# Transformer block with modulation, sparse attention, pooling branch, merge and squared-ReLU MLP

A Trainium2 kernel in raw Bass, and a series of changes to it. Each change is traced through the code, then its result is given.

The kernel runs one block over 1024 tokens: a conditioning vector is turned into scale and shift, the input is normalised and transposed, and projections feed attention over compressed, selected and windowed keys beside a pooling branch. Gates merge both branches, and an output projection and a squared-ReLU MLP follow, each with a residual. Each engine has one instruction stream: the sync engine issues most loads, the scalar engine evicts PSUM and forms rounded high parts, the vector engine forms low parts by subtraction, Pool computes norms and rotary sums, and the tensor engine builds most split products from three matmuls (`three`). Buffers such as `raw`, `h_tmp`, `r_hi`, `x1` and the PSUM banks rotate over two to four slots. Explicit semaphores with hand-counted values order producers, consumers and slot reuse between engines.

## The inputs

The reference program's inputs, by name, type and shape:

~~~text
x: float32 [1, 1024, 1024]
c: float32 [1, 1024]
w_ada: float32 [1, 1024, 6144]
b_ada: float32 [1, 6144]
g_pre_mix: float32 [1, 1024]
g_post_mix: float32 [1, 1024]
w_in: float32 [1, 1024, 3864]
cmp_pe_k: float32 [1, 32, 64]
cmp_w1_k: float32 [1, 2048, 64]
cmp_w2_k: float32 [1, 64, 64]
cmp_pe_v: float32 [1, 32, 64]
cmp_w1_v: float32 [1, 2048, 64]
cmp_w2_v: float32 [1, 64, 64]
w_pool: float32 [1, 4, 128, 128]
pool_scale: float32 [1, 512]
w_br_nsa: float32 [1, 512, 1024]
w_br_pool: float32 [1, 512, 1024]
w_out: float32 [1, 1024, 1024]
g_pre_mlp: float32 [1, 1024]
g_post_mlp: float32 [1, 1024]
w_fc1: float32 [1, 1024, 4096]
w_fc2: float32 [1, 4096, 1024]
~~~

## The kernel

This version passes the check below. Parts that the changes do not touch are left out, as marked.

~~~python
import numpy as np
import concourse.bass as bass
from concourse import mybir
D_MODEL, SEQ, D_FF = 1024, 1024, 4096
N_HEADS, HEAD_DIM, KV_WIDTH = 8, 64, 128
CMP_BLOCK, CMP_STRIDE, WINDOW, SEL_BLOCK, SEL_TOPK = 32, 16, 512, 64, 16
POOL_SIZES = (2, 4, 8, 16)
POOL_WIDTH = 512
EPS = 1e-6
P = 128
KT = D_MODEL // P
TT = SEQ // P
CH = 512
N_CMP = (SEQ - CMP_BLOCK) // CMP_STRIDE + 1
NEG = -1e30
assert SEQ // SEL_BLOCK <= SEL_TOPK
C_Q, C_KC, C_VC, C_KS, C_VS, C_KW, C_VW, C_G, C_U, C_BR = 0, 512, 640, 768, 896, 1024, 1152, 1280, 1304, 1816
N_GATE = 3 * N_HEADS
WV_COLS = 2 * KV_WIDTH + N_GATE
FM_COLS = [C_KC, C_VC] + [C_Q + P * i for i in range(4)] + [C_KS, C_KW] + [C_U + P * i for i in range(4)] \
    + [C_BR + P * i for i in range(16)]
FM_ROPE = {0: 0, 2: 1, 3: 2, 4: 3, 5: 4, 6: 5, 7: 6}
Q_BLOCKS, K_BLOCKS = (2, 3, 4, 5), (6, 7)
N_FM = 12
N_BR = 16
UNITS = TT * N_HEADS // 2
STEPS = 5
SLOTS = 9
HALVES = 2 * N_BR
HALF_OF = dict(zip([i for i in range(UNITS + 1) if i not in (22, 25, 28, 30)], range(2, HALVES - 1)))
assert len(HALF_OF) == HALVES - 3
R_FM, R_MERGE, R_OUT, R_MLP = 0, N_FM + N_BR, N_FM + N_BR + KT, N_FM + N_BR + 2 * KT
A_MERGE, A_MLP = N_FM + N_BR, N_FM + N_BR + KT
def raw_dmas(r):
    return 2 if R_MERGE <= r < R_OUT else 1
def raw_count(r):
    return 16 * sum(raw_dmas(x) for x in range(r % 2, r + 1, 2))
def key_tiles(c):
    first = max(0, c - WINDOW // P)
    return [(0, j) for j in range(c + 1)] + [(1, j) for j in range(first, c + 1)] + [(2, 0)]
def n_banks(u):
    return (len(key_tiles(u // 4)) + 1) // 2
BANKS_BEFORE = [sum(n_banks(v) for v in range(u)) for u in range(UNITS + 1)]
def tp_slot(u, b):
    return b * 7 // n_banks(u)
def score_parts(c, branch):
    first = max(0, c - WINDOW // P) * P if branch else 0
    width = (c + 1) * P - first
    if width <= CH:
        return [(first, width, 0)]
    return [(first, width // 2, 0), (first + width // 2, width // 2, CH)]
def hybrid_block(nc, A, out):
    f32, f32r, bf16 = mybir.dt.float32, mybir.dt.float32r, mybir.dt.bfloat16
    ALU, ACT, AX = mybir.AluOpType, mybir.ActivationFunctionType, mybir.AxisListType
    def place(name, kb, shape, dt):
        pad = nc.sbuf_tensor(name + "_pad", [P, int(kb * 1024)], mybir.dt.uint8) if kb else None
        if pad:
            pad.__enter__()
        guard = nc.sbuf_tensor(name, shape, dt)
# ... lines 60 to 64 left out
    def sem(name):
        return nc.semaphore(name).__enter__()
    def full(t):
        return t.bitcast(f32)
# ... lines 69 to 125 left out
    PAD = 16
# ... lines 127 to 165 left out
    ps = nc.psum_tensor("ps", [P, 8, CH], f32).__enter__()
    q_dram = nc.dram_tensor("q_dram", (TT, P, N_HEADS, P), f32, kind="Internal").ap()
    pool_dram = nc.dram_tensor("pool_dram", (POOL_WIDTH, SEQ), f32, kind="Internal").ap()
    o_dram = nc.dram_tensor("o_dram", (N_HEADS * HEAD_DIM, SEQ), f32, kind="Internal").ap()
    g_dram = nc.dram_tensor("g_dram", (2, KT, 2, P, CH), f32, kind="Internal").ap()
    gt_dram = nc.dram_tensor("gt_dram", (2, D_MODEL), f32, kind="Internal").ap()
    x1_dram = nc.dram_tensor("x1_dram", (SEQ, D_MODEL), f32, kind="Internal").ap()
# ... lines 173 to 234 left out
    OUT_SLOT = (0, 1, 2, 3, 4, 5, 0, 1)
    MLP_SPLITS = ((), (), (2,), (3,), (4,), (5, 6), (7,), ())
    N_SMALL, CONSTS = 7, 12
    ROPES = 2 * len(FM_ROPE)
    K_DMAS, Q_DMAS = 8, 4
    def rope_out_count(i):
        return 16 * sum((Q_DMAS if j < 10 else K_DMAS) for j in range(2 + i % 2, i + 1, 2))
# ... lines 242 to 246 left out
    LOAD_AT = {n: ADD_AT[n - 4] + 2 if n >= 4 else 1 for n in range(4 * KT)}
    block = nc.Block().__enter__()
    @block.sync
    def _(sp):
        def load_raw(r, parts):
            if r >= 2:
                sp.wait_ge(lo_done, r - 1)
            for dst, s in parts:
                sp.dma_start(dst, s).then_inc(raw_in[r % 2], 16)
        def raw_k(r):
            return raw[:, r % 2, :].rearrange("p (k n) -> p k n", n=P)
        def load_fm(a):
            load_raw(R_FM + a, parts=((raw_k(R_FM + a), w_in_v[:, :, FM_COLS[a]:FM_COLS[a] + P]),))
        def ada_piece(n):
            if n >= 8:
                sp.wait_ge(ada_added, n - 7)
            k, part = n % KT, 1 - n // KT
            sp.dma_start(ada[:, n % 8, :], w_ada[k * P:(k + 1) * P, part * 1024:(part + 1) * 1024]) \
              .then_inc(ada_in[n % 8], 16)
# ... lines 266 to 273 left out
        for n in range(4, 16):
            ada_piece(n)
            if n in (5, 7, 9, 11):
                t = (n - 5) // 2
                sp.dma_start(xt[:, t, :], x_v[:, t, :]).then_inc(x_arr[t], 16)
        sp.dma_start(wv_raw[:, :, 0:P], w_in_v[:, :, C_VS:C_VS + P]).then_inc(wv_in, 16)
        sp.dma_start(wv_raw[:, :, P:WV_COLS], w_in_v[:, :, C_VW:C_VW + P + N_GATE]).then_inc(wv_in, 16)
        for t in range(4, TT):
            sp.wait_ge(x_arr[t % 4], 16)
# ... lines 283 to 296 left out
        def ada2_piece(n):
            if n < 4:
                sp.wait_ge(xt_mm, 2 * KT)
            else:
                sp.wait_ge(ada2_added, n - 3)
            k, part = n // 4, n % 4
            sp.dma_start(ada2[:, part, :], w_ada[k * P:(k + 1) * P, 2048 + part * 1024:3072 + part * 1024]) \
              .then_inc(ada2_in[part], 16)
        def rope_stores(a):
            for ch in range(2):
                i = 2 * FM_ROPE[a] + ch
                sp.wait_ge(rope_lo, i - 1)
                for part, kd in ((r_hi, k_hi), (r_lo, k_lo)):
                    for g in range(2):
                        src = full(part[64 * g:64 * g + 64, i % 2, :])
                        if a in K_BLOCKS:
                            for half in range(2):
                                sp.dma_start(full(kd[64 * half:64 * half + 64, 2 * (a - K_BLOCKS[0]) + g, ch * CH:(ch + 1) * CH]),
                                             src).then_inc(rope_out[i % 2], 16)
                        else:
                            row = 0 if part is r_hi else 64
                            sp.dma_start(q_dram[4 * ch:4 * ch + 4, row:row + 64, 2 * (a - Q_BLOCKS[0]) + g, :]
                                         .rearrange("c d q -> d c q"),
                                         src.rearrange("d (c q) -> d c q", q=P)).then_inc(rope_out[i % 2], 16)
        def cmp_load(kv):
            if kv:
                sp.wait_ge(cmp_mm, 1)
            else:
                sp.wait_ge(h_lo, 16)
            sp.dma_start(cw1[:, :, :], A["cmp_w1_v" if kv else "cmp_w1_k"][0]
                         .rearrange("(l p) j -> p l j", p=P)).then_inc(cw_in, 16)
            if kv:
                sp.wait_ge(fm_act, 4)
                sp.wait_ge(bk_made, 1)
            else:
                sp.wait_ge(rope_sum, 2)
                sp.wait_ge(v_mm, TT)
            src = vc_f if kv else kc_f
            for g in range(2):
                for odd in range(2):
                    sp.dma_start(bkx[64 * odd:64 * odd + 64, g, 0:SEQ - odd],
                                 src[64 * g:64 * g + 64, odd:SEQ]).then_inc(bkx_in, 16)
        def bias2():
            sp.wait_ge(acc_zero, 2)
            sp.dma_start(acc2[0:1, :, :], b_ada[:, 2048:6144].rearrange("a (f n) -> a f n", n=1024)) \
              .then_inc(acc_bias, 16)
        for a in range(N_FM):
            if a:
                load_fm(a + 1)
            if a == 1:
                bias2()
            if a == 3:
                cmp_load(0)
            if a == 6:
                cmp_load(1)
            if a - 2 in FM_ROPE and 0 < a - 2 < 6:
                rope_stores(a - 2)
            for n in range(4 * KT):
                if LOAD_AT[n] == a:
                    ada2_piece(n)
            if a == 8:
                for f, g in enumerate(("g_post_mix", "g_post_mlp")):
                    sp.wait_ge(ada2_added, 4 * KT)
                    sp.dma_start(ada2[0:1, f, :], A[g]).then_inc(gp_row_in, 16)
            if a == 9:
                sp.wait_ge(gt_row, 4)
                sp.dma_start(gt_dram.rearrange("(a f) n -> a f n", a=1), ada2[0:1, 0:2, :]).then_inc(gt_st, 16)
                sp.wait_ge(gt_st, 16)
                sp.wait_ge(mod2_mm, 1)
                rope_stores(6)
                rope_stores(7)
            if a == N_FM - 1:
                sp.wait_ge(rope_sum, ROPES)
                sp.wait_ge(rope_lo, ROPES - 2)
                sp.dma_start(wp_raw[:, :, :], A["w_pool"][0].rearrange("g c d -> c g d")).then_inc(wp_in, 16)
        def load_q(c):
            if c == 0:
                for s in range(2):
                    sp.wait_ge(rope_out[s], rope_out_count(ROPES - 2 + s))
                sp.wait_ge(bkx_in, 128)
            if c >= 2:
                sp.wait_ge(score_mm, STEPS * 4 * (c - 1))
            sp.dma_start(full(q_st[:, c % 2, :, :]), q_dram[c]).then_inc(q_in[c % 2], 16)
        load_q(0)
        load_q(1)
        for m in range(1, N_BR):
# ... lines 383 to 385 left out
        def merge_weights(q, b):
            r = R_MERGE + b
            sp.wait_ge(lo_done, 2 * q + (r - 1))
            cols = bass.ds(2 * P * q + b * P, P)
            sp.dma_start(raw_k(r)[:, 0:4, :], w_brp_v[:, :, cols]).then_inc(raw_in[r % 2], 16)
            sp.dma_start(raw_k(r)[:, 4:8, :], w_brn_v[:, :, cols]).then_inc(raw_in[r % 2], 16)
        def merge_gates(q, b, first=False):
            for ch in range(2):
                if not first:
                    sp.wait_ge(merge_ab, 4 * q + (2 * b + ch - 1))
                sp.dma_start(mg[:, ch, :, :], g_dram[:, bass.ds(2 * q + b, 1), ch, :, :]
                             .rearrange("h m p n -> p (h m) n")).then_inc(mg_in[ch], 16)
# ... lines 398 to 402 left out
        for i in range(4):
            sp.dma_start(op_raw[0][:, i, :], pool_dram[i * P:(i + 1) * P, :]).then_inc(op_in[i], 16)
        sp.wait_ge(pv_mm, BANKS_BEFORE[UNITS])
        for i in range(4):
            for v in (UNITS - 5 + i, UNITS - 4 + i):
                sp.wait_ge(o_st[v % 2], 16 * (v // 2 + 1))
            sp.wait_ge(op_in[i], 16)
            sp.dma_start(op_raw[1][:, i, :], o_dram[i * P:(i + 1) * P, :]).then_inc(op_in[i], 16)
        for s in range(2):
            sp.wait_ge(g_st[s], 16 * HALVES // 2)
# ... lines 413 to 457 left out
    def _(pool):
        def made(ins):
            made.n += 1
            ins.then_inc(consts_made, 1)
# ... lines 462 to 467 left out
        for t in (ident, ident_b):
            made(pool.affine_select(out=t[:, :], in_=t[:, :], compare_op=ALU.not_equal, fill=1.0,
                                    base=0, pattern=[[-1, P]], channel_multiplier=1))
        made(pool.affine_select(out=mask_diag[:, :], in_=mask_diag[:, :], compare_op=ALU.is_ge, fill=NEG,
                                base=0, pattern=[[-1, P]], channel_multiplier=1))
        made(pool.affine_select(out=mask_far[:, :], in_=mask_far[:, :], compare_op=ALU.is_gt, fill=NEG,
                                base=0, pattern=[[1, P]], channel_multiplier=-1))
        made(pool.affine_select(out=mask_cmp[:, :, :], in_=mask_cmp[:, :, :], compare_op=ALU.is_ge, fill=NEG,
                                base=1 - CMP_BLOCK, pattern=[[P, TT], [-CMP_STRIDE, 64]], channel_multiplier=1))
        assert made.n == CONSTS
        pool.memset(full(kc_hi[:, :, :]), 0.0).then_inc(cmp_zero, 1)
        pool.memset(full(kc_lo[:, :, :]), 0.0).then_inc(cmp_zero, 1)
        pool.memset(full(vc_st[:, :, :]), 0.0).then_inc(cmp_zero, 1)
        for ch in range(2):
            if ch:
                for i in range(4):
                    pool.wait_ge(wv_hi_s, i + 1)
                    pool.tensor_tensor(wv_lo[:, 2 * i:2 * i + 2, :], wv_raw[:, 2 * i:2 * i + 2, :],
                                       full(wv_hi[:, 2 * i:2 * i + 2, :]), ALU.subtract).then_inc(wv_lo_s, 1)
            sl = slice(4 * ch, 4 * ch + 4)
            pool.wait_ge(x_sq, 4 * ch + 4)
            pool.tensor_scalar(msq[:, sl], msq[:, sl], 1.0 / D_MODEL, EPS, ALU.mult, ALU.add).then_inc(x_ms, 1)
            pool.wait_ge(x_ms, ch + 1)
            pool.tensor_tensor(rstd[:, sl], msq[:, sl], half_neg, ALU.pow).then_inc(x_rstd, 1)
        pool.wait_ge(xt_mm, 2 * KT)
        pool.memset(acc2[:, :, :], 0.0).then_inc(acc_zero, 1)
        pool.wait_ge(cos_in, 32)
        for a, k in FM_ROPE.items():
            for ch in range(2):
                i, sl = 2 * k + ch, slice(ch * CH, (ch + 1) * CH)
                pool.wait_ge(fm_act, 2 * a + ch + 1)
                pool.tensor_tensor(r_sin[:, i % 2, :], r_swap[:, i % 2, :], sin[:, sl], ALU.mult).then_inc(rope_sin, 1)
                pool.wait_ge(rope_sin, i + 1)
                pool.wait_ge(rope_cos, i + 1)
# ... lines 502 to 508 left out
        def mix_store(g):
            for n in (2 * g, 2 * g + 1):
                pool.wait_ge(mix_out, n + 1)
                pool.dma_start(pool_dram[g * P:(g + 1) * P, (n % 2) * CH:(n % 2 + 1) * CH],
                               pm[:, n % 2, :]).then_inc(mix_st[n % 2], 16)
# ... lines 514 to 532 left out
        def gate_store(h):
            m = h // 2
            pool.wait_ge(gate_tanh, h + 1)
            pool.dma_start(g_dram[m // KT, m % KT, h % 2], g_out[:, h % 2, :]).then_inc(g_st[h % 2], 16)
        gate_store(0)
        gate_store(1)
        def guards(u, s):
            n, k = STEPS * u + s, 2 if s == 4 else 1
            pool.wait_ge(exp_done, n + 1)
            pool.tensor_scalar(ssum[:, n % 4, 0:k], ssum[:, n % 4, 0:k], 1e-30, None, ALU.max).then_inc(guard_done, 1)
        def split_gate_block(a):
            pool.wait_ge(lo_done, R_FM + a)
            pool.wait_ge(hi_done, R_FM + a + 1)
            pool.tensor_tensor(a_lo[:, a % 2, :], raw[:, (R_FM + a) % 2, :], full(a_hi[:, a % 2, :]),
                               ALU.subtract).then_inc(lo_done, 1)
        for it in range(UNITS + 1):
            half = HALF_OF.get(it)
# ... lines 550 to 571 left out
        def rstd_of(ms, sem_in, sem_ms, sem_out, t):
            pool.wait_ge(sem_in, t + 1)
            pool.tensor_scalar(ms, ms, 1.0 / D_MODEL, EPS, ALU.mult, ALU.add).then_inc(sem_ms, 1)
            pool.wait_ge(sem_ms, t + 1)
            pool.tensor_tensor(ms, ms, half_neg[:, 0:1], ALU.pow).then_inc(sem_out, 1)
        for t in range(TT):
            rstd_of(stat[:, t:t + 1], y_ms, y_scaled, y_rstd, t)
            rstd_of(stat[:, 8 + t:9 + t], x1_ms, x1_norm, x1_rstd, t)
            pool.dma_start(x1_v[:, t, :], x1[:, t % 2, :]).then_inc(x1_st[t % 2], 16)
        def squares(j):
            for n in range(8):
                pool.wait_ge(relu_done, 8 * j + (n + 1))
                pool.tensor_tensor(relu[:, n % 2, :], relu[:, n % 2, :], relu[:, n % 2, :], ALU.mult).then_inc(sq_done, 1)
        squares(0)
        with pool.Fori(1, D_FF // CH) as j:
# ... lines 587 to 592 left out
    def _(act):
        def split_hi(r, dst, free):
            act.wait_ge(raw_in[r % 2], raw_count(r))
            if free:
                act.wait_ge(*free)
            act.activation(dst, raw[:, r % 2, :], ACT.Copy).then_inc(hi_done, 1)
        def split_a(a):
            free = None
            if a >= 2:
                free = (fm_mm, 2 * a - 2) if a - 2 < N_FM else (gate_mm, 2 * (a - 2 - N_FM) + 2)
            split_hi(R_FM + a, a_hi[:, a % 2, :], free)
        act.wait_ge(c_in, 16)
        act.activation(silu_c, c_col, ACT.Tanh, scale=0.5).then_inc(silu_steps, 1)
        def square_x(t):
            act.wait_ge(x_arr[t % 4], 16 * (t // 4 + 1))
            if t:
                act.wait_ge(x_sq, t)
            act.activation(junk[:, :], xt[:, t, :], ACT.Square, accum_out=msq[:, t:t + 1]).then_inc(x_sq, 1)
        for t in range(4):
            square_x(t)
        def v_evict(t):
            b = 4 + t % 4
            act.wait_ge(v_mm, t + 1)
            act.activation(v_st[:, t, :, 0:64], ps[:, b, 0:256].rearrange("p (f d) -> p f d", d=64),
                           ACT.Copy).then_inc(v_hi, 1)
            act.activation(gates[:, t, :], ps[:, b, 256:WV_COLS], ACT.Tanh, scale=0.5).then_inc(v_hi, 1)
        def wv_split(i):
            act.activation(wv_hi[:, 2 * i:2 * i + 2, :], wv_raw[:, 2 * i:2 * i + 2, :], ACT.Copy).then_inc(wv_hi_s, 1)
        act.wait_ge(wv_in, 32)
        wv_split(0)
        act.wait_ge(mod_done, 2)
        for n in range(2 * KT):
            act.wait_ge(xt_mm, n + 1)
            if n >= 2:
                act.wait_ge(h_lo, n - 1)
            k = n % KT
            act.activation(h_tmp[:, n % 2, :], ps[:, n % 4, :], ACT.Identity, scale=scale[:, k:k + 1],
                           bias=shift[:, k:k + 1]).then_inc(h_made, 1)
            if n < 3:
                wv_split(n + 1)
            if 1 <= n < 5:
                square_x(n + 3)
            if 8 <= n < 12:
                v_evict(n - 8)
        split_a(0)
        split_a(1)
        for t in range(4, TT):
            v_evict(t)
        def rope_hi_part(i):
            act.wait_ge(rope_sum, i + 1)
            if i >= 4:
                act.wait_ge(rope_out[i % 2], rope_out_count(i - 2))
            act.activation(r_hi[:, i % 2, :], r_cos[:, i % 2, :], ACT.Copy).then_inc(rope_hi, 1)
        def fm_evict(a, ch):
            g = 2 * a + ch
            act.wait_ge(fm_mm, g + 1)
            bank, sl = g % 4, slice(ch * CH, (ch + 1) * CH)
# ... lines 650 to 657 left out
            elif a == 1:
                act.activation(vc_f[:, sl], ps[:, bank, :], ACT.Copy).then_inc(fm_act, 1)
            else:
                if ch == 0:
                    if a == 8:
                        act.wait_ge(pool_zero, 3)
                    else:
                        act.wait_ge(pooled_lo, a - 8)
                act.activation(pu[:, PAD + ch * CH:PAD + (ch + 1) * CH], ps[:, bank, :], ACT.Copy).then_inc(fm_act, 1)
        def gelu(kv):
            act.wait_ge(cmp_mm, kv + 1)
            act.activation(gelu_x[:, kv, :], ps[0:64, 6, P * kv:P * kv + 126], ACT.Copy).then_inc(gelu_c, 1)
            act.wait_ge(gelu_d, 5 * kv + 3)
            act.activation(gelu_t[:, kv, :], gelu_t[:, kv, :], ACT.Tanh, scale=float(np.sqrt(2 / np.pi))).then_inc(gelu_c, 1)
        def cmp_store():
            act.wait_ge(cmp_zero, 3)
            act.wait_ge(cmp2_mm, 2)
            for half in range(2):
                act.activation(kc_hi[64 * half:64 * half + 64, :, 0:N_CMP],
                               ps[0:64, 6, 256:382].rearrange("p (g n) -> p g n", g=2), ACT.Copy).then_inc(cmp_hi, 1)
            act.activation(vc_st[0:N_CMP, :, 0:64], ps[0:N_CMP, 6, 384:512].rearrange("p (g d) -> p g d", g=2),
                           ACT.Copy).then_inc(cmp_hi, 1)
        def pooled_hi_part(g):
            act.wait_ge(pooled, 2 * g + 2)
            if g:
                act.wait_ge(mix_mm, 2 * g)
            act.activation(pp_hi[:, :], ps_ab[(g + 1) % 2][:, PAD:], ACT.Copy).then_inc(pooled_hi, 1)
        def mix_evict(g):
            for ch in range(2):
                n = 2 * g + ch
                act.wait_ge(mix_mm, n + 1)
                if n >= 2:
                    act.wait_ge(mix_st[n % 2], 16 * (n // 2))
                act.activation(pm[:, n % 2, :], ps[:, 4 + n % 2, :], ACT.Copy, scale=pool_sc[:, g:g + 1]) \
                    .then_inc(mix_out, 1)
        for a in range(N_FM):
# ... lines 694 to 706 left out
            if a == 8:
                act.wait_ge(wp_in, 16)
                act.activation(wp_hi[:, :, :], wp_raw[:, :, :], ACT.Copy).then_inc(wp_hi_s, 1)
            if a >= 8:
                pooled_hi_part(a - 8)
            if a >= 9:
                mix_evict(a - 9)
        def gate_evict(h):
            act.wait_ge(gate_mm, h + 1)
            if h >= 2:
                act.wait_ge(g_st[h % 2], 16 * (h // 2))
            act.activation(g_out[:, h % 2, :], ps[:, 6 if h == 1 else 7, :], ACT.Tanh, scale=0.5).then_inc(gate_tanh, 1)
# ... lines 719 to 743 left out
        def transposed_hi(u, b):
            n = BANKS_BEFORE[u] + b
            act.wait_ge(tp_mm, n + 1)
            if n >= 3:
                act.wait_ge(pv_mm, n - 2)
            w = 256 * min(2, len(key_tiles(u // 4)) - 2 * b)
            act.activation(pt_hi[:, n % 3, 0:w], ps[:, 4 + n % 2, 0:w], ACT.Copy).then_inc(pthi, 1)
        def merge_w_hi(q, b, free):
            r = R_MERGE + b
            act.wait_ge(raw_in[r % 2], 32 * q + raw_count(r))
            act.wait_ge(*free)
            act.activation(a_hi[:, b, :], raw[:, r % 2, :], ACT.Copy).then_inc(hi_done, 1)
# ... lines 756 to 776 left out
        def out_w_hi(n):
            r, s = R_OUT + n, OUT_SLOT[n]
            act.wait_ge(raw_in[r % 2], raw_count(r))
            if 2 <= n < 6:
                act.wait_ge(merge_pool, KT)
            if n >= 6:
                act.wait_ge(y_mm, TT)
            act.activation(b_hi[s][:, :], raw[:, r % 2, :], ACT.Copy).then_inc(hi_done, 1)
# ... lines 785 to 827 left out
        def mlp_split(j, n, first=False):
            s = (R_MLP + n) % 2
            act.wait_ge(raw_in[s], 64 * j + raw_count(R_MLP + n))
            if n < 4:
                if first and n < 2:
                    act.wait_ge(merge_mm, 2 * KT - 2 + 2 * n)
                else:
                    act.wait_ge(fc1_mm, 8 * j + (-1, 0, 3, 4)[n])
                act.activation(a_hi[:, (A_MLP + n) % 2, :], raw[:, s, :], ACT.Copy).then_inc(hi_done, 1)
            else:
                if first:
                    act.wait_ge(y_mm, 2 * TT)
                else:
                    act.wait_ge(fc2_mm, 2 * TT * j)
                act.activation(b_hi[n - 4][:, :], raw[:, s, :], ACT.Copy).then_inc(hi_done, 1)
        for n in range(2, 6):
            out_w_hi(n)
# ... lines 845 to 848 left out
        def mlp(j, first=False):
# ... lines 850 to 852 left out
            for n in range(8):
# ... lines 854 to 862 left out
                act.wait_ge(sq_done, 8 * j + (n + 1))
                act.activation(hid_hi[:, m, ch * CH:(ch + 1) * CH], relu[:, n % 2, :], ACT.Copy).then_inc(hid_hi_s, 1)
        h2_evict(1)
        mlp(0, first=True)
        with act.Fori(1, D_FF // CH) as j:
            mlp(j)
        for t in range(TT):
            act.wait_ge(y2_added, 2 * TT * (D_FF // CH - 1) + 2 * t + 2)
            if t:
                act.wait_ge(f_ms, t)
            act.activation(junk3[:, :], y[:, t, :], ACT.Square, accum_out=stat[:, 16 + t:17 + t]).then_inc(f_ms, 1)
    @block.vector
    def _(dve):
        def split_lo(r, dst, hi, src=None):
            dve.wait_ge(hi_done, r + 1)
            dve.tensor_tensor(dst, raw[:, r % 2, :] if src is None else src, full(hi), ALU.subtract).then_inc(lo_done, 1)
        def split_a(a):
            split_lo(R_FM + a, a_lo[:, a % 2, :], a_hi[:, a % 2, :])
        dve.wait_ge(silu_steps, 1)
        dve.tensor_scalar(silu_c, silu_c, 0.5, 0.5, ALU.mult, ALU.add).then_inc(silu_steps, 1)
        dve.wait_ge(silu_steps, 2)
        dve.tensor_tensor(silu_c, silu_c, c_col, ALU.mult).then_inc(silu_steps, 1)
        dve.wait_ge(silu_steps, 3)
        dve.wait_ge(acc_bias, 16)
        def normalise_x(ch):
            dve.wait_ge(x_rstd, ch + 1)
            for t in range(4 * ch, 4 * ch + 4):
                dve.tensor_scalar(xt[:, t, :], xt[:, t, :], rstd[:, t:t + 1], None, ALU.mult).then_inc(x_norm, 1)
        for n in range(16):
            dve.wait_ge(ada_in[n % 8], 16 * (n // 8 + 1))
            if n % KT:
                dve.wait_ge(ada_added, n)
            k, part = n % KT, 1 - n // KT
            sl = slice(part * 1024, (part + 1) * 1024)
            dve.scalar_tensor_tensor(out=ada_acc[:, sl], in0=ada[:, n % 8, :], scalar=silu_c[:, k:k + 1],
                                     in1=ada_acc[:, sl], op0=ALU.mult, op1=ALU.add).then_inc(ada_added, 1)
            if n == 13:
                dve.wait_ge(mod_mm, 1)
                dve.wait_ge(g_pre_in, 16)
                dve.scalar_tensor_tensor(out=scale, in0=ps[:, 7, 8:16], scalar=1.0, in1=g_pre, op0=ALU.add,
                                         op1=ALU.mult).then_inc(mod_done, 1)
        normalise_x(0)
        dve.wait_ge(mod_mm, 2)
        dve.tensor_copy(shift, ps[:, 7, 0:8]).then_inc(mod_done, 1)
        def split_h(src, n, made, hi_s, lo_s):
            k, sl = n % KT, slice((n // KT) * CH, (n // KT + 1) * CH)
            dve.wait_ge(made, n + 1)
            dve.tensor_copy(act_hi[:, k, sl], src[:, n % 2, :]).then_inc(hi_s, 1)
            dve.wait_ge(hi_s, n + 1)
            dve.tensor_tensor(act_lo[:, k, sl], src[:, n % 2, :], full(act_hi[:, k, sl]), ALU.subtract).then_inc(lo_s, 1)
        def v_split(t):
            dve.wait_ge(v_hi, 2 * t + 2)
            dve.tensor_tensor(v_st[:, t, :, 64:128], ps[:, 4 + t % 4, 0:256].rearrange("p (f d) -> p f d", d=64),
                              full(v_st[:, t, :, 0:64]), ALU.subtract).then_inc(v_lo, 1)
        for n in range(2 * KT):
            split_h(h_tmp, n, h_made, h_hi, h_lo)
            if n == 7:
# ... lines 920 to 926 left out
        dve.wait_ge(v_hi, 2 * TT)
        dve.tensor_scalar(gates[:, :, :], gates[:, :, :], 0.5, 0.5, ALU.mult, ALU.add).then_inc(gates_done, 1)
        def rope_cos_part(a, ch):
            i, g = 2 * FM_ROPE[a] + ch, 2 * a + ch
# ... lines 931 to 940 left out
        def rope_lo_part(i):
            dve.wait_ge(rope_hi, i - 1)
            dve.tensor_tensor(r_lo[:, i % 2, :], r_cos[:, i % 2, :], full(r_hi[:, i % 2, :]), ALU.subtract) \
                .then_inc(rope_lo, 1)
# ... lines 945 to 954 left out
        def gelu(kv):
            x, t = gelu_x[:, kv, :], gelu_t[:, kv, :]
            n = 5 * kv
            dve.wait_ge(gelu_c, 2 * kv + 1)
            dve.tensor_tensor(t, x, x, ALU.mult).then_inc(gelu_d, 1)
            dve.wait_ge(gelu_d, n + 1)
            dve.tensor_scalar(t, t, 0.044715, 1.0, ALU.mult, ALU.add).then_inc(gelu_d, 1)
            dve.wait_ge(gelu_d, n + 2)
            dve.tensor_tensor(t, t, x, ALU.mult).then_inc(gelu_d, 1)
            dve.wait_ge(gelu_c, 2 * kv + 2)
            dve.scalar_tensor_tensor(out=t, in0=t, scalar=1.0, in1=x, op0=ALU.add, op1=ALU.mult).then_inc(gelu_d, 1)
            dve.wait_ge(gelu_d, n + 4)
            dve.tensor_scalar(t, t, 0.5, None, ALU.mult).then_inc(gelu_d, 1)
        def cmp_store():
            dve.wait_ge(cmp_hi, 3)
            for half in range(2):
                dve.tensor_tensor(kc_lo[64 * half:64 * half + 64, :, 0:N_CMP],
                                  ps[0:64, 6, 256:382].rearrange("p (g n) -> p g n", g=2),
                                  full(kc_hi[0:64, :, 0:N_CMP]), ALU.subtract).then_inc(cmp_lo, 1)
            dve.tensor_tensor(vc_st[0:N_CMP, :, 64:128], ps[0:N_CMP, 6, 384:512].rearrange("p (g d) -> p g d", g=2),
                              full(vc_st[0:N_CMP, :, 0:64]), ALU.subtract).then_inc(cmp_lo, 1)
        def pooled_part(g):
            w = POOL_SIZES[g]
            s, p = ps_ab[g % 2], ps_ab[(g + 1) % 2]
            dve.wait_ge(pool_add, sum(range(1, g + 2)))
            dve.tensor_tensor(s[:, PAD:PAD + w], s[:, PAD:PAD + w], inv_cnt[:, g, 0:w], ALU.mult).then_inc(pooled_w, 1)
            dve.scalar_tensor_tensor(out=p[:, PAD + w:], in0=s[:, PAD + w:], scalar=1.0 / w, in1=pu[:, PAD + w:],
                                     op0=ALU.mult, op1=ALU.subtract).then_inc(pooled, 1)
            dve.wait_ge(pooled_w, g + 1)
            dve.tensor_tensor(p[:, PAD:PAD + w], s[:, PAD:PAD + w], pu[:, PAD:PAD + w], ALU.subtract).then_inc(pooled, 1)
            dve.wait_ge(pooled_hi, g + 1)
            dve.tensor_tensor(pp_lo[:, :], p[:, PAD:], full(pp_hi[:, :]), ALU.subtract).then_inc(pooled_lo, 1)
# ... lines 987 to 995 left out
        def gt_rows(f):
            dve.wait_ge(gp_row_in, 32)
            for half in range(2):
                sl = slice(half * CH, (half + 1) * CH)
                dve.wait_ge(gt_mm, 2 * f + half + 1)
                dve.tensor_tensor(ada2[0:1, f, sl], ps[0:1, 4 + half, :], ada2[0:1, f, sl], ALU.mult).then_inc(gt_row, 1)
        def mod2_columns():
            dve.wait_ge(mod2_mm, 1)
            dve.tensor_copy(shift2, ps[:, 7, 0:8]).then_inc(mod2_done, 1)
            dve.scalar_tensor_tensor(out=scale2, in0=ps[:, 7, 8:16], scalar=1.0, in1=g_mlp, op0=ALU.add,
                                     op1=ALU.mult).then_inc(mod2_done, 1)
        for a in range(N_FM):
# ... lines 1008 to 1029 left out
            if a == 8:
                cmp_store()
                dve.wait_ge(wp_hi_s, 1)
                dve.tensor_tensor(wp_lo[:, :, :], wp_raw[:, :, :], full(wp_hi[:, :, :]), ALU.subtract).then_inc(wp_lo_s, 1)
            if a >= 8:
                pooled_part(a - 8)
        def transposed_lo(u, b):
            n = BANKS_BEFORE[u] + b
            dve.wait_ge(pthi, n + 1)
            w = 256 * min(2, len(key_tiles(u // 4)) - 2 * b)
            dve.tensor_tensor(pt_lo[:, n % 3, 0:w], ps[:, 4 + n % 2, 0:w], full(pt_hi[:, n % 3, 0:w]),
                              ALU.subtract).then_inc(ptlo, 1)
        def neg_max(u, s):
            c, n = u // 4, STEPS * u + s
# ... lines 1044 to 1053 left out
            dve.tensor_scalar(negm[:, n % 4, 0:k], smax[:, n % 4, 0:k], NEG / 10, -HEAD_DIM ** -0.5, ALU.max,
                              ALU.mult).then_inc(negm_done, 1)
        def normalise(u, s):
            c, n = u // 4, STEPS * u + s
# ... lines 1058 to 1070 left out
        def merge_split(m):
            q, b = m
            s = (R_MERGE + b) % 2
            dve.wait_ge(hi_done, 2 * q + (R_MERGE + b + 1))
            dve.tensor_tensor(a_lo[:, b, :], raw[:, s, :], full(a_hi[:, b, :]), ALU.subtract).then_inc(lo_done, 1)
        dve.wait_ge(gates_done, 1)
        for it in range(UNITS + 1):
# ... lines 1078 to 1085 left out
                if i % 2 == 0 and 0 <= n < STEPS * UNITS:
                    normalise(n // STEPS, n % STEPS)
                if i == 1 and it == UNITS:
                    dve.wait_ge(lo_done, R_MERGE)
                    merge_split((0, 0))
            if it:
                v = it - 1
                dve.wait_ge(o_half, v + 1)
                if v >= 2:
                    dve.wait_ge(o_st[v % 2], 16 * (v // 2))
                dve.tensor_tensor(o_out[:, v % 2, :], ps[0:64, 6, 0:256], o_tmp[:, v % 2, :],
                                  ALU.add).then_inc(o_sum, 1)
        for i in range(KT):
            hi, lo = op_hi[i // 4][:, i % 4, :], op_lo[i // 4][:, i % 4, :]
            dve.wait_ge(op_hi_s, i + 1)
            dve.tensor_tensor(lo, op_raw[i // 4][:, i % 4, :], full(hi), ALU.subtract).then_inc(op_lo_s, 1)
            if i == 3:
                merge_split((0, 1))
        def out_split(n):
            s = OUT_SLOT[n]
            split_lo(R_OUT + n, b_lo[s][:, :], b_hi[s][:, :])
        def merged_lo(q, b):
            tile = bass.ds(2 * q + b, 1)
            dve.wait_ge(merge_hi, 2 * q + (b + 1))
            dve.scalar_tensor_tensor(out=act_lo[:, tile, :].rearrange("p k n -> p (k n)"), in0=m_a[:, b, :], scalar=0.5,
                                     in1=full(act_hi[:, tile, :]).rearrange("p k n -> p (k n)"), op0=ALU.mult,
                                     op1=ALU.subtract).then_inc(merge_lo, 1)
        def merge(q, first=False, last=False):
            for b in range(2):
                if first and b == 0:
                    pass
# ... lines 1117 to 1136 left out
        merge(0, first=True)
        with dve.Fori(1, KT // 2 - 1) as q:
            merge(q)
        merge(KT // 2 - 1, last=True)
        out_split(1)
        merged_lo(KT // 2 - 1, 1)
        for n in range(2, 8):
            out_split(n)
        def mlp_split(j, n):
            s = (R_MLP + n) % 2
            dve.wait_ge(hi_done, 8 * j + (R_MLP + n + 1))
            dst, hi = (a_lo[:, (A_MLP + n) % 2, :], a_hi[:, (A_MLP + n) % 2, :]) if n % 8 < 4 else \
                (b_lo[n - 4][:, :], b_hi[n - 4][:, :])
            dve.tensor_tensor(dst, raw[:, s, :], full(hi), ALU.subtract).then_inc(lo_done, 1)
        dve.wait_ge(gt_in, 32)
        for t in range(TT):
            yt = y[:, t, :]
            dve.wait_ge(y_rstd, t + 1)
            dve.scalar_tensor_tensor(out=yt, in0=yt, scalar=stat[:, t:t + 1], in1=gt1[:, :], op0=ALU.mult,
                                     op1=ALU.mult).then_inc(y_gated, 1)
            dve.wait_ge(y_gated, t + 1)
            dve.wait_ge(xi_in[t % 2], 16 * (t // 2 + 1))
            if t >= 2:
                dve.wait_ge(x1_st[t % 2], 16 * (t // 2))
                dve.wait_ge(x1_ms, t - 1)
            dve.tensor_tensor(x1[:, t % 2, :], yt, x_in[:, t % 2, :], ALU.add).then_inc(x1_made, 1)
            dve.wait_ge(x1_rstd, t + 1)
            dve.tensor_scalar(yt, x1[:, t % 2, :], stat[:, 8 + t:9 + t], None, ALU.mult).then_inc(x1n_made, 1)
            if t == 5:
                for m in range(KT):
                    split_h(h2_tmp, m, h2_made, h2_hi, h2_lo)
                mlp_split(0, 0)
                mlp_split(0, 1)
        for m in range(KT, 2 * KT):
            split_h(h2_tmp, m, h2_made, h2_hi, h2_lo)
        def final(t):
            yt = y[:, t, :]
            dve.wait_ge(f_rstd, t + 1)
            dve.scalar_tensor_tensor(out=yt, in0=yt, scalar=stat[:, 16 + t:17 + t], in1=gt2[:, :], op0=ALU.mult,
                                     op1=ALU.mult).then_inc(f_gated, 1)
            dve.wait_ge(f_gated, t + 1)
            dve.wait_ge(x1i_in[t % 2], 16 * (t // 2 + 1))
            if t >= 2:
                dve.wait_ge(out_st[t % 2], 16 * (t // 2))
            dve.tensor_tensor(fin[:, t % 2, :], yt, x1_in[:, t % 2, :], ALU.add).then_inc(f_made, 1)
        def mlp(j, first=False, last=False):
            for n in range(8):
                m, ch = 2 * (n // 4) + n % 2, (n // 2) % 2
                sl = slice(ch * CH, (ch + 1) * CH)
# ... lines 1186 to 1196 left out
            for n in range(2 * TT):
# ... lines 1198 to 1200 left out
                if first:
                    dve.tensor_copy(yt, ps[:, 4 + n % 4, :]).then_inc(y2_added, 1)
                else:
                    dve.wait_ge(y2_added, 2 * TT * j + (n - 2 * TT + 1))
                    dve.tensor_tensor(yt, ps[:, 4 + n % 4, :], yt, ALU.add).then_inc(y2_added, 1)
                if last and half and t:
                    final(t - 1)
# ... lines 1208 to 1213 left out
    def _(pe):
        def three(dst, wh, wl, mh, ml, start, stop):
            pe.matmul(dst, wh, mh, start=start, stop=False)
            pe.matmul(dst, wh, ml, start=False, stop=False)
            return pe.matmul(dst, wl, mh, start=False, stop=stop)
        def mod_columns(part):
            for n in range(8 * part, 8 * part + 8):
                ins = pe.matmul(ps[:, 7, n:n + 1], ada_acc[:, n * P:(n + 1) * P], ones[:, 0:1], start=True, stop=True)
            ins.then_inc(mod_mm, 1)
        def x_transposes(n):
            ch, k = n // KT, n % KT
            if n % KT == 0:
                pe.wait_ge(x_norm, 4 * ch + 4)
            if n >= 4:
                pe.wait_ge(h_made, n - 3)
            for t in range(4):
                ins = pe.transpose(ps[:, n % 4, t * P:(t + 1) * P], xt[:, 4 * ch + t, k * P:(k + 1) * P], ident[:, :])
            ins.then_inc(xt_mm, 1)
        def values_and_gates(ch, k):
            pe.wait_ge(h_lo, KT * ch + k + 1)
            for t in range(4 * ch, 4 * ch + 4):
                if ch and k == 0:
                    pe.wait_ge(v_lo, t - 3)
                    pe.wait_ge(v_hi, 2 * t - 6)
                tok = slice(t * P, (t + 1) * P)
                ins = three(ps[:, 4 + t % 4, 0:WV_COLS], act_hi[:, k, tok], act_lo[:, k, tok], wv_hi[:, k, :],
                            wv_lo[:, k, :], k == 0, k == KT - 1)
                if k == KT - 1:
                    ins.then_inc(v_mm, 1)
        pe.wait_ge(consts_made, CONSTS)
        pe.wait_ge(ada_added, 8)
        mod_columns(1)
        pe.wait_ge(ada_added, 16)
        pe.wait_ge(mod_done, 1)
        mod_columns(0)
        for n in range(8):
            x_transposes(n)
        pe.wait_ge(mod_done, 2)
        for k in range(KT):
            pe.wait_ge(wv_lo_s, k // 2 + 1)
            values_and_gates(0, k)
            if k >= 4:
                x_transposes(4 + k)
        for k in range(KT):
            if k < 4:
                x_transposes(12 + k)
            values_and_gates(1, k)
        def project(a, bank, ch, ks, done=None):
            sl = slice(ch * CH, (ch + 1) * CH)
            for k in ks:
                w = slice(k * P, (k + 1) * P)
                ins = three(ps[:, bank, :], a_hi[:, a % 2, w], a_lo[:, a % 2, w], act_hi[:, k, sl], act_lo[:, k, sl],
                            k == 0, k == KT - 1)
            return ins
        def compress(kv):
# ... lines 1269 to 1276 left out
        def compress2():
            pe.wait_ge(gelu_d, 10)
            pe.matmul(ps[0:64, 6, 256:382], w2k[:, :], gelu_t[:, 0, :], start=True, stop=True).then_inc(cmp2_mm, 1)
            for g in range(2):
                ins = pe.matmul(ps[0:N_CMP, 6, 384 + 64 * g:448 + 64 * g], gelu_t[:, 1, N_CMP * g:N_CMP * (g + 1)],
                                w2v[:, :], start=True, stop=True)
            ins.then_inc(cmp2_mm, 1)
# ... lines 1284 to 1316 left out
        for a in range(N_FM):
            pe.wait_ge(lo_done, R_FM + a + 1)
            for ch in range(2):
                g = 2 * a + ch
                if g >= 4:
                    pe.wait_ge(fm_act, g - 3)
                    if a - 2 in FM_ROPE:
                        pe.wait_ge(rope_cos, 2 * FM_ROPE[a - 2] + ch + 1)
                ins = project(a, g % 4, ch, range(KT))
                ins.then_inc(fm_mm, 1)
# ... lines 1327 to 1520 left out
_INS = ["x", "c", "w_ada", "b_ada", "g_pre_mix", "g_post_mix", "w_in", "cmp_pe_k", "cmp_w1_k", "cmp_w2_k", "cmp_pe_v",
        "cmp_w1_v", "cmp_w2_v", "w_pool", "pool_scale", "w_br_nsa", "w_br_pool", "w_out", "g_pre_mlp", "g_post_mlp",
        "w_fc1", "w_fc2"]
def shape_constants():
# ... lines 1525 to 1527 left out
    cos = np.tile(np.cos(ang), (4, 1)).astype(np.float32)
# ... lines 1529 to 1532 left out
def kernel(**inputs):
# ... lines 1534 to 1538 left out
    aps = {n: nc.dram_tensor("in_" + n, a.shape, mybir.dt.from_np(a.dtype), kind="ExternalInput").ap()
           for n, a in arrays.items()}
    out = nc.dram_tensor("out", (1, SEQ, D_MODEL), mybir.dt.float32, kind="ExternalOutput").ap()
# ... lines 1542 to 1545 left out
~~~

## The check

Each version is built for the chip and then run in the instruction-level simulator with its race detector on. The run must end, and the outputs must be finite and agree with the reference within bounds. A version can fail by a data race (a PSUM bank conflict among them), a semaphore race, a deadlock, NaN or inf, wrong values, a read of memory that it has not written, or a refusal by the build. The simulator fills memory that was never written with NaN and refuses most reads of bytes that still belong to an earlier tile.

## Change 1, to the kernel above

~~~diff
--- before.py
+++ after.py
@@ -480,10 +480,10 @@
         pool.memset(full(vc_st[:, :, :]), 0.0).then_inc(cmp_zero, 1)
         for ch in range(2):
             if ch:
-                for i in range(4):
+                for i in range(2):
                     pool.wait_ge(wv_hi_s, i + 1)
-                    pool.tensor_tensor(wv_lo[:, 2 * i:2 * i + 2, :], wv_raw[:, 2 * i:2 * i + 2, :],
-                                       full(wv_hi[:, 2 * i:2 * i + 2, :]), ALU.subtract).then_inc(wv_lo_s, 1)
+                    pool.tensor_tensor(wv_lo[:, 4 * i:4 * i + 4, :], wv_raw[:, 4 * i:4 * i + 4, :],
+                                       full(wv_hi[:, 4 * i:4 * i + 4, :]), ALU.subtract).then_inc(wv_lo_s, 1)
             sl = slice(4 * ch, 4 * ch + 4)
             pool.wait_ge(x_sq, 4 * ch + 4)
             pool.tensor_scalar(msq[:, sl], msq[:, sl], 1.0 / D_MODEL, EPS, ALU.mult, ALU.add).then_inc(x_ms, 1)
~~~

The Pool engine now forms `wv_lo` in two subtractions of four k-tiles each instead of four of two, with one `wv_lo_s` increment per subtraction. Two things are to be checked: whether each `wv_hi_s` wait covers every slice of `wv_hi` that the subtraction behind it reads, and whether `wv_lo_s` reaches each count that the tensor engine waits for before `values_and_gates(0, k)`.

On the scalar engine `wv_split(i)` writes `wv_hi[:, 2 * i:2 * i + 2, :]` and adds one to `wv_hi_s`, so count 1 stands for k-tiles 0 and 1. `wv_split(1)` is issued behind the `h_tmp` activation of n = 0. That activation waits for `mod_done` 2, which the vector engine gives only after `normalise_x(0)`, so after Pool's first `x_rstd`. Pool's next step is `pool.wait_ge(wv_hi_s, i + 1)` with i = 0, and `wv_split(0)` also precedes the activation. Both conditions therefore hold before the activation starts. The released subtraction reads `wv_hi` k-tiles 0 to 3, and tiles 2 and 3 have never been written.

`wv_lo_s` receives two increments in all. The tensor engine waits for `k // 2 + 1`, which asks for 3 at k = 4 and 4 at k = 6, so it would stop at k = 4. That second fault is met later: Pool's bad read comes before even the first `wv_lo_s` increment, which k = 0 already needs.

Verdict: it reads memory that it has not written, or goes out of bounds.

Result: the version read memory that it had not written, or went out of bounds.

~~~text
RuntimeError: Attempt to read data for sbuf tensor wv_hi (id: 100) accessed memory that's partially uninitialized
~~~

## Change 2, to the kernel above

~~~diff
--- before.py
+++ after.py
@@ -364,7 +364,8 @@
                 sp.wait_ge(gt_st, 16)
                 sp.wait_ge(mod2_mm, 1)
                 rope_stores(6)
-                rope_stores(7)
+            if a - 2 in FM_ROPE and a - 2 not in (0, 6):
+                rope_stores(a - 2)
             if a == N_FM - 1:
                 sp.wait_ge(rope_sum, ROPES)
                 sp.wait_ge(rope_lo, ROPES - 2)
~~~

The explicit `rope_stores(7)` is replaced by a conditional call of `rope_stores(a - 2)` for blocks 2 to 5 and 7, while the earlier conditional call stays in the loop. Two things are to be checked: whether `rope_out` counts match the stores that `rope_hi_part` and `load_q` wait for, and whether `r_hi` and `r_lo` still hold the named block whenever a store reads them.

Blocks 2 to 5 now pass both conditionals at a = 4 to 7, so each is stored twice. For i = 2 one call makes four DMAs and adds 64 to `rope_out[0]`; two calls add 128. `rope_hi_part(4)` still waits for 64, which the first call alone delivers. `load_q` waits for 512, which eight query calls per parity reach without any key store.

Since 64 releases `rope_hi_part(4)`, that write to `r_hi[:, 0, :]` is not ordered against the second call's reads, which wait only for `rope_lo`. Neither count stands for all the stores any longer, but each needs DMAs of the second call to matter.

What is met first is the destination. At a = 4 both calls write the same `q_dram` rows for block 2, and before i = 2 each waits only for `rope_lo` 1. No `rope_out` wait stands between them. The Trainium skill's DMA page says two DMAs on one queue and engine are not ordered in their writes; a completion semaphore must be awaited. The second call's very first DMA is an unordered write over the first call's.

Verdict: it fails with a data race.

Result: the version failed with a data race.

~~~text
RaceCondition: Single-core race (core 0)
WRITE(q_dram) without proper synchronization with prior op WRITE(q_dram) that updates rope_out0 to 16, but this WRITE only waited on rope_out0 >= 0. Both are SDMA packets (numbered per (queue, engine) ring, over the whole run, in the order their producers registered them): prior is packets on HWDGE queue of SP (qSPDynamicHW) engines 0,1,2,3,4,5,6,7,8,9,10,11,12,13,14,15 (#65 on engine 0); current is packets on HWDGE queue of SP (qSPDynamicHW) engines 0,1,2,3,4,5,6,7,8,9,10,11,12,13,14,15 (#77 on engine 0): same ring (engine 0), but no packet from #65 up to (not including) #77 carries DMB or WB [cut]
[cut]
~~~

## Change 3, to the kernel above

~~~diff
--- before.py
+++ after.py
@@ -901,7 +901,7 @@
                 dve.wait_ge(g_pre_in, 16)
                 dve.scalar_tensor_tensor(out=scale, in0=ps[:, 7, 8:16], scalar=1.0, in1=g_pre, op0=ALU.add,
                                          op1=ALU.mult).then_inc(mod_done, 1)
-        normalise_x(0)
+                normalise_x(0)
         dve.wait_ge(mod_mm, 2)
         dve.tensor_copy(shift, ps[:, 7, 0:8]).then_inc(mod_done, 1)
         def split_h(src, n, made, hi_s, lo_s):
~~~

The call `normalise_x(0)` moves from after the vector engine's sixteen `ada` steps to inside step 13, following the computation of `scale`. Two things are to be checked: whether `x_rstd` can reach 1 without any `ada_added` increment that now comes after the call, and whether the `square_x` reads of `xt` tiles 0 to 3 are complete before `normalise_x(0)` overwrites them.

Pool gives `x_rstd` 1 after `x_sq` reaches 4, and the scalar engine makes those four increments in `square_x(0)` to `square_x(3)`, each behind its `x_arr` wait. The sync engine issues the four tile loads after `ada_piece` 5, 7, 9 and 11. Piece 11 waits for `ada_added` 4, the largest count in the chain. Step 13 itself has already waited for `ada_added` 13, so the counts needed exist before the call. Only 15 and 16 come after it. `mod_mm` 1, awaited earlier in the same step, needs only `ada_added` 8 and the constants. `x_rstd` 1 therefore arrives, and steps 14 and 15 follow.

Each square reads `xt[:, t, :]` and increments `x_sq` at its completion. Pool's `x_sq` 4 wait stands before the `x_ms` step, the power and `x_rstd`, so all four reads of tiles 0 to 3 are over before `normalise_x(0)` passes `dve.wait_ge(x_rstd, ch + 1)`. The condition `n == 13` holds once, so `x_norm` gets its four increments once, and the transposes still wait for 4 before reading `xt`.

Verdict: it passes the check.

Result: the version passed the check.
